# Transformer stack with mixed attention, routed experts, S5 and feed-forward layers

A Trainium2 kernel in raw Bass, and a series of changes to it. Each change is traced through the code, then its result is given.

The kernel keeps 256 token rows of 1024 features in the SBUF buffer `X` and runs the layers over it, with each engine's program written out separately and ordered by named semaphores. The sync engine streams weights into the six-slot `ring`, the PE multiplies into the eight banks of `ps`, ScalarE and the DVE evacuate the banks, and GpSimd builds SBUF tables. In the expert loop of `NE` = 16 passes the PE forms gate and up products in banks 0 to 3, transposes the routing weights `Gw` into bank 7, and writes the scattered result back to banks 0 to 3, from which the DVE adds it to `X`. Counting semaphores such as `expert_mm`, `sct_mm`, `scatter_mm` and `x_added` grow by a fixed amount per pass, so waits are affine in `e`. Order within one engine often comes from the `Chain` helper, which increments a private semaphore and waits for it.

## The inputs

The reference program's inputs, by name, type and shape:

~~~text
x: float32 [1, 256, 1024]
rel_bias: float32 [32, 8]
ln1_g: float32 [1, 1024]
w_in: float32 [1, 1024, 1440]
a_q_norm_g: float32 [1, 64]
a_k_norm_g: float32 [1, 64]
a_sink: float32 [1, 8]
cq_norm_g: float32 [1, 384]
w_qb: float32 [1, 384, 768]
ckv_norm_g: float32 [1, 256]
w_kvb: float32 [1, 256, 1024]
b_qn_g: float32 [1, 64]
b_qr_g: float32 [1, 32]
b_kn_g: float32 [1, 64]
b_kr_g: float32 [1, 32]
out_a_g: float32 [1, 512]
out_b_g: float32 [1, 512]
w_o: float32 [1, 1024, 1024]
ln2_g: float32 [1, 1024]
w_router: float32 [1, 1024, 16]
w_gate: float32 [1, 16, 1024, 1024]
w_up: float32 [1, 16, 1024, 1024]
w_down: float32 [1, 16, 1024, 1024]
c_2: float32 [1, 1024]
norm_g_2: float32 [2, 2, 1024]
ada_w_2: float32 [2, 2, 1024, 3072]
ada_b_2: float32 [2, 2, 3072]
s5_w_in_2: float32 [1, 1024, 1024]
s5_lam_re_2: float32 [1, 64, 64]
s5_lam_im_2: float32 [1, 64, 64]
s5_log_dt_2: float32 [1, 64]
s5_b_re_2: float32 [1, 64, 64, 16]
s5_b_im_2: float32 [1, 64, 64, 16]
s5_c_re_2: float32 [1, 64, 16, 64]
s5_c_im_2: float32 [1, 64, 16, 64]
s5_d_2: float32 [1, 1024]
s5_w_glu_2: float32 [1, 1024, 1024]
s5_w_out_2: float32 [1, 1024, 1024]
fox_w_in_2: float32 [1, 1024, 3088]
fox_b_f_2: float32 [1, 16]
fox_w_out_2: float32 [1, 1024, 1024]
ffn_w_up_2: float32 [2, 1024, 5632]
ffn_conv_w_2: float32 [2, 3, 2816]
ffn_conv_b_2: float32 [2, 2816]
ffn_w_down_2: float32 [2, 2816, 1024]
final_g_2: float32 [1024]
~~~

## The kernel

This version passes the check below. Parts that the changes do not touch are left out, as marked.

~~~python
from contextlib import ExitStack
import concourse.bass as bass
import numpy as np
from concourse import mybir
F32 = mybir.dt.float32
ALU = mybir.AluOpType
ACT = mybir.ActivationFunctionType
AX = mybir.AxisListType
ds = bass.ds
P = 128
D = 1024
T = 256
NT = T // P
NC = D // P
EPS = 1e-6
NEG = -1e30
PI = 3.1415925
TURN = (6.28125, 8117 / 2 ** 22, 2 * np.pi - 6.28125 - 8117 / 2 ** 22)
MAGIC = 1.5 * 2 ** 23
BANK = 512
AH, AKV, AD = 8, 2, 64
WINDOW = 128
BUCKETS, MAX_DISTANCE = 32, 128
BH, QL, KVL, NOPE, ROPE, VD = 8, 384, 256, 64, 32, 64
BQ = NOPE + ROPE
Z_K, Z_V, Z_CQ = 512, 640, 768
Z_CKV = Z_CQ + QL
Z_KR = Z_CKV + KVL
Z_W = Z_KR + ROPE
Z_COLS = [(0, 512), (512, 512), (1024, Z_W - 1024)]
LINE = 2 * T - 1
NE, FF = 16, 1024
CAP = 2 * T // NE
S5G, S5C, S5P = 64, 16, 64
PAIRS = S5G // 2
TB = 16
FH, FD = 16, 64
DFF = 2816
NF = DFF // P
LAYERS = 4
SLOTS = 6
SLOT = 4096
ADA_STEPS = LAYERS * 6
COLS = {}
def _layout():
    at = 0
    for name, n in [("ln1", 8), ("ln2", 8), ("cq", 3), ("ckv", 2), ("outg", 8), ("norm", 32), ("s5d", 8),
                    ("convw", 2 * 3 * NF), ("convb", 2 * NF), ("adab", LAYERS * 24), ("c", 8), ("lre", PAIRS),
                    ("lim", PAIRS), ("ldt", PAIRS), ("bf", 1)]:
        COLS[name] = (at, n)
        at += n
    COLS["all"] = (0, at)
_layout()
ROWS = {"aq": (0, 64), "ak": (64, 64), "qn": (128, 64), "qr": (192, 32), "kn": (224, 64), "kr": (288, 32),
        "sink": (320, 8), "all": (0, 328)}
CONST = {"ident": (0, 128), "anti": (128, 128), "mask": (256, 256), "sel4": (512, 32), "sel1": (544, 1),
# ... lines 57 to 60 left out
    def part(name):
        a, n = CONST[name]
        return k[:, a:a + n]
# ... lines 64 to 129 left out
ADA_AT = [3, 3, 2, 2, 2, 2, 2, 8]
assert sum(ADA_AT) == ADA_STEPS
def build(nc, x, cons, cols, rows, relb, wrt, wff, bf16z, w_in, w_qb, w_kvb, w_o, w_gate, w_up, w_down, ada_w,
          s5_in, s5_glu, s5_out, bpad, craw, fox_in, fox_out, up0, dn0, up1, dn1, final_g, out):
    order, slot_of, nth_of, before = weight_plan()
    line_dram = nc.dram_tensor("bias_line", [AH, BANK], F32).ap()
    with ExitStack() as ctx:
        def sb(name, shape, dt=F32):
            return ctx.enter_context(nc.sbuf_tensor(name, shape, dt))
        sems = {}
        def S(name):
            if name not in sems:
                sems[name] = ctx.enter_context(nc.semaphore(name))
            return sems[name]
        ps = ctx.enter_context(nc.psum_tensor("ps", [P, 8, BANK], F32))
        ring = sb("ring", [P, SLOTS, SLOT])
        X = sb("X", [P, NT, D])
        XN = sb("XN", [P, NT, D])
        HT = sb("HT", [P, NC, T])
# ... lines 149 to 162 left out
        WN = 18560
        W = sb("W", [P, WN])
        def carve(*sizes):
            at, parts = 0, []
            for n in sizes:
                parts.append(W[:, at:at + n])
                at += n
            assert at <= WN, at
            return parts
        def K(name, rows_=P):
            a, n = CONST[name]
            return kc[0:rows_, a:a + n]
        def C(name, i=0):
            a, n = COLS[name]
            assert i < n
            return pc[:, a + i:a + i + 1]
        def CC(name):
            a, n = COLS[name]
            return pc[:, a:a + n]
        def R(name):
            a, n = ROWS[name]
            return pr[:, a:a + n]
# ... lines 185 to 195 left out
        PT = PT_.rearrange("p (b n) -> p b n", b=2)
# ... lines 197 to 200 left out
        cT = HTf[:, 0:5 * T].rearrange("p (c t) -> p c t", c=5)
        Pex = HTf.rearrange("p (h k) -> p h k", h=8)
        ss13 = sb("ss13", [P, NT, 13])
        rs13 = sb("rs13", [P, NT, 13])
# ... lines 205 to 208 left out
        UNITS = 8
# ... lines 210 to 230 left out
        sk = sk_.rearrange("p (k n) -> p k n", k=6)
        lg = sb("lg", [P, NT, NE])
        aff = sb("aff", [P, NT, NE])
        posT = sb("posT", [P, NT, NE])
        rmx = sb("rmx", [P, 4, NT])
        m8 = sb("m8", [NE, 8])
        mag = sb("mag", [P, PAIRS])
        (_, _, uT_, Bst_, Cst_, E_, et_, tu_, w_, g_, o_) = carve(
# ... lines 239 to 243 left out
        E = E_.rearrange("p (s k t) -> p s k t", s=4, k=2)
# ... lines 245 to 251 left out
        apd = ap_.rearrange("p (b t) -> p b t", b=2)
        cv = cv_.rearrange("p (b t) -> p b t", b=2)
        sl = sl_.rearrange("p (b t) -> p b t", b=2)
        gg = gg_.rearrange("p (b t) -> p b t", b=2)
        (GBx, fqT_, fkT_, fv_, nf_, ft_, PT2_) = carve(D, NC * T, NC * T, NT * D, FH * 384, 4 * T, 2 * BANK)
        fqT = fqT_.rearrange("p (c t) -> p c t", c=NC)
        fkT = fkT_.rearrange("p (c t) -> p c t", c=NC)
        fv = fv_.rearrange("p (t n) -> p t n", t=NT)
        nf = nf_.rearrange("p (h j) -> p h j", h=FH)
        ft = ft_.rearrange("p (k t) -> p k t", k=4)
        PT2 = PT2_.rearrange("p (b n) -> p b n", b=2)
        Fc = sb("Fc", [P, NT, FH])
        filled_sem = [S(f"slot{i}_filled") for i in range(SLOTS)]
        N_PARAMS = 7
        FOX_U = [(0, 0), (0, 1), (1, 0), (1, 1)]
        def fox_scores(h, n):
            o = (h // 2 % 2) * T
            return ps[:, 2 * (h % 2) + h // 4, o:o + n]
        class Chain:
            def __init__(self, eng, name):
                self.eng, self.sem, self.n, self.i, self.per, self.m = eng, S(name), 0, None, 0, 0
            def __call__(self, ins):
                ins.then_inc(self.sem, 1)
                if self.i is None:
                    self.n += 1
                    self.eng.wait_ge(self.sem, self.n)
                else:
                    self.m += 1
                    self.eng.wait_ge(self.sem, self.i * self.per + (self.n + self.m))
            def enter(self, i, per):
                self.i, self.per, self.m = i, per, 0
            def leave(self, times):
                assert self.m == self.per, (self.m, self.per)
                self.n += times * self.per
                self.i = None
        block = ctx.enter_context(nc.Block())
        @block.sync
        def _(sp):
            sp.dma_start(X[:, :, :], x.rearrange("b (t p) d -> p (b t) d", p=P)).then_inc(S("x_loaded"), 16)
            def begin(name, i):
                if before[name, i]:
                    sem, value = released(*before[name, i])
                    sp.wait_ge(S(sem), value)
                return slot_of[name, i]
            def load(s, n, src):
                dst = ring[:, s, 0:n]
                if len(src.shape) == 3:
                    dst = dst.rearrange("p (c n) -> p c n", c=src.shape[1])
                sp.dma_start(dst, src).then_inc(filled_sem[s], 16)
            def columns(w, i):
                return w.rearrange("(c p) n -> p c n", p=P)[:, :, BANK * i:BANK * i + BANK]
            expert_src = [w[0].rearrange("e (c p) n -> p (e c) n", p=P) for w in (w_gate, w_up, w_down)]
            def expert(e, first):
                for j in range(SLOTS):
                    if first:
                        s = begin("expert", j)
                    else:
                        s = slot_of["expert", j]
                        sp.wait_ge(S("expert_mm"), e * SLOTS + (j + 1 - SLOTS))
                    load(s, SLOT, expert_src[j // 2][:, ds(e * NC + 4 * (j % 2), 4), :])
# ... lines 312 to 320 left out
            for name, i in order:
# ... lines 322 to 334 left out
                elif name == "expert" and i == 0:
                    expert(0, True)
                    with sp.Fori(1, NE) as e:
                        expert(e, False)
                elif name == "s5":
# ... lines 340 to 355 left out
        def _(pe):
            def filled(name, i, more=0):
                s = slot_of[name, i]
                pe.wait_ge(filled_sem[s], more * 16 + 16 * (nth_of[name, i] + 1))
                return ring[:, s, :]
            def mm(o, l, r, a, z_, **kw):
                return pe.matmul(o, l, r, start=a, stop=z_, skip_group_check=True, **kw)
            def turn(k):
# ... lines 364 to 373 left out
            def ht_ready(k):
                pe.wait_ge(S("ht_act"), k + 1)
                pe.wait_ge(S("ht_dve"), k + 1)
# ... lines 377 to 392 left out
            def ada(k):
                for n in range(ada_done[0], ada_done[0] + ADA_AT[k]):
                    ada_step(n)
                ada_done[0] += ADA_AT[k]
            def rows_by_columns(name, i, lhs, banks, sem):
                w = filled(name, i).rearrange("p (c n) -> p c n", c=NC)
                for t in range(NT):
                    for c in range(NC):
                        last = mm(ps[:, banks[t], :], lhs[:, c, t * P:t * P + P], w[:, c, :], c == 0, c == NC - 1)
                    last.then_inc(S(sem), 1)
            def features(name, i, rhs, banks, sem):
                w = filled(name, i).rearrange("p (c n) -> p c n", c=NC)
                for f in range(4):
                    for c in range(NC):
                        last = mm(ps[:, banks[f // 2], (f % 2) * T:(f % 2) * T + T], w[:, c, f * P:f * P + P],
                                  rhs[:, c, :], c == 0, c == NC - 1)
                    if f % 2:
                        last.then_inc(S(sem), 1)
            def gate_rows(layer, banks):
                for c in range(NC):
                    last = mm(ps[:, banks[c // 4], (c % 4) * P:(c % 4) * P + P],
                              mod[:, layer, 16 + c:17 + c].to_broadcast([P, P]), ident, True, True)
                last.then_inc(S("gate_mm"), 1)
            pe.wait_ge(S("params"), 16 * N_PARAMS)
            mm(ps[0:AH, 6, 0:LINE], rb[:, :], K("onehot", BUCKETS + 1), True, True).then_inc(S("line_mm"), 1)
            turn(0)
            ht_ready(0)
            for n, (_, w) in enumerate(Z_COLS):
                wz = filled("w_in", n).rearrange("p (c n) -> p c n", c=NC)
                for t in range(NT):
                    for c in range(NC):
                        last = mm(ps[:, 2 * n + t, 0:w], HT[:, c, t * P:t * P + P], wz[:, c, 0:w], c == 0, c == 7)
                    last.then_inc(S("z_mm"), 1)
            ada(0)
# ... lines 427 to 453 left out
            for t in range(NT):
                for n in range(2):
                    for c in range(3):
                        last = mm(ps[:, 2 * t + n, 0:384], cT[:, c, t * P:t * P + P],
                                  wq[:, c, 384 * n:384 * n + 384], c == 0, c == 2)
                    last.then_inc(S("qkv_mm"), 1)
            wk = filled("qkvb", 1)[:, 0:2 * 1024].rearrange("p (c n) -> p c n", c=2)
            pe.wait_ge(S("ka_copied"), 1)
            for t in range(NT):
                for n in range(2):
                    if t == 1 and n == 1:
                        pe.wait_ge(S("qkv_copied"), 1)
                    for c in range(2):
                        last = mm(ps[:, (4, 5, 6, 0)[2 * t + n], :], cT[:, 3 + c, t * P:t * P + P],
                                  wk[:, c, BANK * n:BANK * n + BANK], c == 0, c == 1)
                    last.then_inc(S("qkv_mm"), 1)
# ... lines 470 to 483 left out
            def scores(u):
                if u < 4:
                    t = u % 2
                    for h in range(8):
                        o = ps[:, h // 2, (h % 2) * T:(h % 2) * T + T]
                        if u < 2:
                            mm(o, qTa[0:AD, h, t * P:t * P + P], kTa[0:AD, h // 4, :], True, False)
                            last = mm(o, K("anti"), Lb[:, h, P * (1 - t):P * (1 - t) + T], False, True)
                        else:
                            last = mm(o, qTb[0:BQ, h, t * P:t * P + P], kTb[0:BQ, h, :], True, True)
                else:
                    t, half = FOX_U[u - 4]
                    n = P * (t + 1)
                    for h in range(8):
                        f, r = (8 * half + h) // 2, h % 2
                        last = mm(fox_scores(h, n),
                                  fqT[64 * r:64 * r + 64, f, t * P:t * P + P], fkT[64 * r:64 * r + 64, f, 0:n],
                                  True, True)
                last.then_inc(S("scores_mm"), 1)
            def key_tiles(u):
                return 1 if u >= 4 and FOX_U[u - 4][0] == 0 else 2
            def turn_probs(u, j):
                g = 4 * u + j
                pe.wait_ge(S("exp_done"), 8 * u + 2 * j + 2)
                if g >= 2:
                    pe.wait_ge(S("pt_copied"), g - 1)
                for h in range(2):
                    for kb in range(key_tiles(u)):
                        o = (2 * h + kb) * P
                        last = pe.transpose(ps[:, 4 + j % 2, o:o + P], Pex[:, 2 * j + h, kb * P:kb * P + P], ident)
                last.then_inc(S("pt_turned"), 1)
            def outputs(u, j):
# ... lines 516 to 520 left out
                nk = key_tiles(u)
                for hh in range(2):
                    h = 2 * j + hh
                    for kb in range(nk):
                        if u < 2:
# ... lines 526 to 528 left out
                        else:
                            a = 512 * FOX_U[u - 4][1] + 64 * h
                            v = fv[:, kb, a:a + 64]
                        o = (2 * hh + kb) * P
                        last = mm(ps[:, 6, 64 * h:64 * h + 64], pt[:, j % 2, o:o + P], v, kb == 0, kb == nk - 1)
                last.then_inc(S("pv_mm"), 1)
            def attention(u0, between):
# ... lines 536 to 556 left out
            for t in range(NT):
                for c in range(NC):
                    last = mm(ps[:, 4, t * NE:t * NE + NE], HT[:, c, t * P:t * P + P], wr[:, c, :], c == 0, c == 7)
            last.then_inc(S("logits_mm"), 1)
            pe.wait_ge(S("aff_ready"), 1)
            for t in range(NT):
                last = pe.transpose(ps[0:NE, 5, t * P:t * P + P], aff[:, t, :], ident)
            last.then_inc(S("aff_turned"), 1)
            ada(7)
            pe.wait_ge(S("pos_ready"), 1)
            for t in range(NT):
                last = pe.transpose(ps[:, 6, t * NE:t * NE + NE], aft[0:NE, 5, t * P:t * P + P],
                                    K("ident")[0:NE, 0:NE])
            last.then_inc(S("pos_turned"), 1)
            pe.wait_ge(S("gall_ready"), 1)
            for c in range(NC):
                if c == 7:
                    pe.wait_ge(S("xe_copied"), 1)
                for t in range(NT):
                    last = mm(ps[:, c % 7, :], XN[:, t, c * P:c * P + P], Gall[:, t, :], t == 0, t == 1)
                last.then_inc(S("xe_mm"), 1)
            pe.wait_ge(S("xe_copied"), 8)
            pe.wait_ge(S("ada_kept"), ADA_STEPS)
            with pe.Fori(0, NE) as e:
                def grouped(j, lhs, bank, first):
                    w = filled("expert", j, e).rearrange("p (c n) -> p c n", c=4)
                    for n in range(2):
                        for c in range(4):
                            last = mm(ps[32 * c:32 * c + 32, bank + n, :], lhs[:, c, :],
                                      w[:, c, BANK * n:BANK * n + BANK], first, not first,
                                      tile_position=(0, 32 * c))
                    last.then_inc(S("expert_mm"), 1)
                pe.wait_ge(S("xe_ready"), e + 1)
                pe.wait_ge(S("x_added"), e * 4 + 4)
                for j in range(4):
                    grouped(j, xe[:, 4 * (j % 2):4 * (j % 2) + 4, :], 2 * (j // 2), j % 2 == 0)
                pe.wait_ge(S("gw_ready"), e + 1)
                for t in range(NT):
                    last = pe.transpose(ps[:, 7, t * P:t * P + P], Gw[:, t, :], ident)
                last.then_inc(S("sct_mm"), 1)
                for s_, (src, sem) in enumerate(((Gs, "g_copied"), (Us, "u_copied"))):
                    pe.wait_ge(S(sem), e + 1)
                    for f in range(NC):
                        last = mm(ps[:, 4, s_ * T + f * CAP:s_ * T + f * CAP + CAP], src[:, f * P:f * P + P],
                                  K("sel4"), True, True)
                last.then_inc(S("sum_mm"), 1)
                pe.wait_ge(S("act_ready"), e + 1)
                for j in range(4, 6):
                    grouped(j, aT[:, 4 * (j % 2):4 * (j % 2) + 4, :], 5, j == 4)
                pe.wait_ge(S("y0_copied"), e + 1)
                pe.wait_ge(S("y1_copied"), e + 1)
                pe.wait_ge(S("sct_copied"), e + 1)
                for n in range(2):
                    for t in range(NT):
                        mm(ps[:, 2 * n + t, :], ScT[:, t * P:t * P + P], Ys[:, BANK * n:BANK * n + BANK],
                           True, True).then_inc(S("scatter_mm"), 1)
            turn(3)
# ... lines 614 to 617 left out
            def bu(i, b, q):
                if q == 0:
                    pe.wait_ge(S(f"bst{b}_loaded"), i * 16 + 16)
                for k in range(2):
                    last = mm(ps[:, q, k * T:k * T + T], Bst[:, b, k, q, :],
                              uT[:, ds(i * 2 + b, 1), :].rearrange("p a t -> p (a t)"), True, True)
                last.then_inc(S("bu_mm"), 1)
            def cy(i, b, q):
                if q == 0:
                    pe.wait_ge(S("cst_ready"), i * 2 + (b + 1))
                pe.wait_ge(S("rot_out"), i * 8 + (4 * b + q + 1))
                for k, (c, s_) in enumerate(((0, 0), (2, 1), (2, 2), (1, 3))):
                    last = mm(ps[32 * q:32 * q + 32, 4 + b, 0:T], Cst[:, b, q, c, :], ov[:, q, s_, :], k == 0,
                              k == 3, tile_position=(0, 32 * q))
                last.then_inc(S("cy_mm"), 1)
            def s5_tiles(i, ahead):
                for b in range(2):
                    for q in range(4):
                        cy(i, b, q)
                        if b == 0:
                            bu(i, 1, q)
                        elif ahead:
                            bu(i + 1, 0, q)
# ... lines 641 to 654 left out
            def ffn(k, turned):
# ... lines 656 to 658 left out
                for b in range(4, 8):
                    mm(ps[:, b, :], zb[0:1, 0:P], zb[0:1, :], True, False)
                def up(i, b, first=False):
                    w = filled(f"up{k}", b, i)[:, 0:2048].rearrange("p (a c n) -> p a c n", a=2, c=NC)
                    if not first:
                        pe.wait_ge(S("g_ready"), i * 2 + (NF * k + b - 1))
                    for a in range(2):
                        for c in range(NC):
                            last = mm(ps[:, b, a * T:a * T + T], w[:, a, c, :], HT[:, c, :], c == 0, c == NC - 1)
                    last.then_inc(S("up_mm"), 1)
                def down(i, b):
                    w = filled(f"down{k}", b, i)
                    pe.wait_ge(S("g_ready"), i * 2 + (NF * k + b + 1))
                    for n in range(2):
                        for t in range(NT):
                            last = mm(ps[:, 4 + 2 * n + t, :], gg[:, b, t * P:t * P + P],
                                      w[:, BANK * n:BANK * n + BANK], False, False)
                    last.then_inc(S("down_mm"), 1)
# ... lines 677 to 685 left out
                for b in range(4, 8):
                    mm(ps[:, b, :], zb[0:1, 0:P], zb[0:1, :], False, True).then_inc(S("ffn_mm"), 1)
            ffn(0, 4)
            turn(5)
# ... lines 690 to 726 left out
        def _(act):
# ... lines 728 to 735 left out
            def root(k):
                act.wait_ge(S("var_ready"), k + 1)
                act.activation(std[:, :], ss[:, :], ACT.Sqrt).then_inc(S("std_ready"), 1)
            def features_in(k, scale, bias):
                for c in range(4):
                    act.wait_ge(S("xn_turned"), 4 * k + c // 2 + 1)
                    last = act.activation(HT[:, c, :], ps[:, c // 2, (c % 2) * T:(c % 2) * T + T],
                                          ACT.Identity if bias else ACT.Copy,
                                          **({"bias": bias(c)} if bias else {}), scale=scale(c) if scale else 1.0)
                last.then_inc(S("ht_act"), 1)
            def ada_step(n):
                act.wait_ge(S("ada_mm"), n + 1)
                act.activation(adaS[:, n % 2, :], ps[:, 7, :], ACT.Copy).then_inc(S("ada_copied"), 1)
                act.wait_ge(S("ada_turned"), n + 1)
                act.activation(modraw[:, n // 6, 4 * (n % 6):4 * (n % 6) + 4], ps[:, 7, 0:4],
                               ACT.Copy).then_inc(S("ada_kept"), 1)
            ada_done = [0]
            def ada(k):
                for n in range(ada_done[0], ada_done[0] + ADA_AT[k]):
                    ada_step(n)
                ada_done[0] += ADA_AT[k]
# ... lines 757 to 843 left out
            with act.Fori(0, NE) as e:
                act.wait_ge(S("expert_mm"), e * 6 + 2)
                act.activation(Gs.rearrange("p (b n) -> p b n", b=2), ps[:, 0:2, :],
                               ACT.Copy).then_inc(S("g_copied"), 1)
                act.wait_ge(S("sct_mm"), e + 1)
                act.activation(ScT[:, :], ps[:, 7, 0:T], ACT.Copy).then_inc(S("sct_copied"), 1)
                act.wait_ge(S("sum_mm"), e + 1)
                act.activation(sT[:, :], ps[:, 4, 0:T], ACT.Silu).then_inc(S("silu_done"), 1)
                act.wait_ge(S("expert_mm"), e * 6 + 6)
                act.activation(Ys[:, 0:BANK], ps[:, 5, :], ACT.Copy).then_inc(S("y0_copied"), 1)
            def cst(i, b):
                for r in range(2):
                    for k, (part, sign) in enumerate(((0, 1.0), (1, -1.0), (0, -1.0))):
                        last = act.activation(Cst[64 * r:64 * r + 64, b, :, k, 16 * r:16 * r + 16],
                                              Ck[64 * r:64 * r + 64, ds(i * 8 + 4 * b, 4), part, :], ACT.Copy,
                                              scale=sign)
                last.then_inc(S("cst_ready"), 1)
            root(2)
            def bst(i, b):
                act.dma_start(Bst_[:, 1024 * b:1024 * b + 1024],
                              bpad[ds(i * 2 + b, 1)].rearrange("a p n -> p (a n)")
                              ).then_inc(S(f"bst{b}_loaded"), 16)
# ... lines 866 to 877 left out
            def y_out(i, b):
                act.wait_ge(S("cy_mm"), i * 8 + (4 * b + 4))
                act.activation(HT[:, ds(i * 2 + b, 1), :].rearrange("p a t -> p (a t)"), ps[:, 4 + b, 0:T],
                               ACT.Copy).then_inc(S("y_copied"), 1)
# ... lines 882 to 936 left out
        def _(pool):
            own = Chain(pool, "pool_own")
            tt = pool.tensor_tensor
            pool.wait_ge(S("s5a"), 4)
            for c_, s_ in ((Bc, Bs), (Ac, As)):
                own(pool.memset(c_[:, :, 0:1], 1.0))
                own(pool.memset(s_[:, :, 0:1], 0.0))
                if c_ is Bc:
                    own(pool.tensor_copy(c_[:, :, 1:2], tk[:, 6, :].unsqueeze(2)))
                    own(pool.tensor_copy(s_[:, :, 1:2], tk[:, 5, :].unsqueeze(2)))
                else:
                    own(pool.tensor_copy(c_[:, :, 1:2], tk[:, 10, :].unsqueeze(2)))
                    own(pool.tensor_copy(s_[:, :, 1:2], tk[:, 11, :].unsqueeze(2)))
                m = 1
                while m < TB:
# ... lines 952 to 958 left out
                    own(tt(a, fc, fs, ALU.mult))
                    own(pool.tensor_copy(nc_, b))
                    own(tt(ns_, a, a, ALU.add))
                    fc, fs = nc_, ns_
                    m *= 2
                    if m < TB:
                        bc, bs = (f.to_broadcast([P, PAIRS, m]) for f in (fc, fs))
                        lo = slice(0, m)
                        hi = slice(m, 2 * m)
                        t1 = ptmp_[:, 0:PAIRS * m].rearrange("p (r m) -> p r m", m=m)
                        own(tt(t1, s_[:, :, lo], bs, ALU.mult))
                        own(tt(c_[:, :, hi], c_[:, :, lo], bc, ALU.mult))
                        own(tt(c_[:, :, hi], c_[:, :, hi], t1, ALU.subtract))
                        own(tt(t1, s_[:, :, lo], bc, ALU.mult))
                        own(tt(s_[:, :, hi], c_[:, :, lo], bs, ALU.mult))
                        own(tt(s_[:, :, hi], s_[:, :, hi], t1, ALU.add))
            pool.wait_ge(S("xe_copied"), 8)
            pool.tensor_copy(xe[:, :, :], xeA[:, :, 0:CAP]).then_inc(S("xe_ready"), 1)
            with pool.Fori(1, NE) as e:
                pool.wait_ge(S("expert_mm"), e * 6 - 2)
                pool.tensor_copy(xe[:, :, :], xeA[:, :, ds(e * CAP, CAP)]).then_inc(S("xe_ready"), 1)
            pool.wait_ge(S("x_added"), 4 * NE + 4)
            pool.memset(Cst_, 0.0).then_inc(S("cst_zero"), 1)
            def table(pair, q, done, done_out=None):
                def a(x):
                    return x[:, ds(pair, 1), :].rearrange("p r m -> p (r m)").unsqueeze(2).to_broadcast([P, TB, TB])
                def b(x):
                    return x[:, ds(pair, 1), :].to_broadcast([P, TB, TB])
                def v(x):
                    return x.rearrange("p (a b) -> p a b", b=TB)
                if done is not None:
                    pool.wait_ge(S("e_ready"), done)
                if done_out is not None:
                    pool.wait_ge(S("rot_out"), done_out)
                tt(v(et[:, 0, :]), a(As), b(Bs), ALU.mult)
                tt(v(E[:, q, 0, :]), a(Ac), b(Bc), ALU.mult)
                tt(v(et[:, 1, :]), a(As), b(Bc), ALU.mult)
                own(tt(v(E[:, q, 1, :]), a(Ac), b(Bs), ALU.mult))
                tt(E[:, q, 0, :], E[:, q, 0, :], et[:, 0, :], ALU.subtract)
                tt(E[:, q, 1, :], E[:, q, 1, :], et[:, 1, :], ALU.add).then_inc(S("e_ready"), 1)
            def back(ct, q):
                pool.wait_ge(S("scan_done"), ct * 4 + (q + 1))
                for k in range(2):
                    last = tt(ov[:, q, 2 * k:2 * k + 2, :], E[:, q, k:k + 1, :].to_broadcast([P, 2, T]),
                              gv[:, q, :, :], ALU.mult)
                last.then_inc(S("rot_out"), 1)
            for q in range(4):
                table(q, q, q or None)
            with pool.Fori(0, NC - 1) as ct:
                own.enter(ct, 4)
                for q in range(4):
# ... lines 1010 to 1015 left out
        def _(v):
            own = Chain(v, "dve_own")
            tt, ts, stt = v.tensor_tensor, v.tensor_scalar, v.scalar_tensor_tensor
            def norm(k):
                for t in range(NT):
                    last = v.tensor_tensor_reduce(XN[:, t, :], X[:, t, :], X[:, t, :], 1.0, 0.0, ALU.mult, ALU.add,
                                                  ss[:, t:t + 1])
                own(last)
                ts(ss[:, :], ss[:, :], 1.0 / D, EPS, ALU.mult, ALU.add).then_inc(S("var_ready"), 1)
                v.wait_ge(S("std_ready"), k + 1)
                own(v.reciprocal(rs[:, :], std[:, :]))
            def normed(k):
                for t in range(NT):
                    last = ts(XN[:, t, :], X[:, t, :], rs[:, t:t + 1], None, ALU.mult)
                last.then_inc(S("xn_normed"), 1)
            def features_in(k, scale, bias):
                for c in range(4, 8):
                    v.wait_ge(S("xn_turned"), 4 * k + c // 2 + 1)
                    src = ps[:, c // 2, (c % 2) * T:(c % 2) * T + T]
                    if scale is None:
                        last = v.tensor_copy(HT[:, c, :], src)
                    elif bias is None:
                        last = ts(HT[:, c, :], src, scale(c), None, ALU.mult)
                    else:
                        last = ts(HT[:, c, :], src, scale(c), bias(c), ALU.mult, ALU.add)
                last.then_inc(S("ht_dve"), 1)
            def bcast(col, shape):
                return col.unsqueeze(2).to_broadcast(shape)
# ... lines 1044 to 1060 left out
            for t in range(NT):
# ... lines 1062 to 1064 left out
                ts(z[:, t, Z_CKV:Z_KR], z[:, t, Z_CKV:Z_KR], ss13[:, t, 11:12], None, ALU.mult)
                last = stt(z[:, t, Z_KR:Z_W], z[:, t, Z_KR:Z_W], ss13[:, t, 12:13], R("kr"), ALU.mult, ALU.mult)
            last.then_inc(S("zc_normed"), 1)
            v.wait_ge(S("zc_normed"), 1)
# ... lines 1069 to 1127 left out
                v.wait_ge(S("kb_turned"), g + 1)
                t, h = g // 2, 4 * (g % 2)
                v.tensor_copy(kTb[0:BQ, h:h + 4, t * P:t * P + P],
                              ps[0:BQ, (4 + g) % 7, :].rearrange("p (h t) -> p h t", h=4)
                              ).then_inc(S("kb_copied"), 1)
            def unit(u):
                fox = u >= 4
                t, half = FOX_U[u - 4] if fox else (u % 2, u // 2)
                n = P * (t + 1) if fox else T
                v.wait_ge(S("scores_mm"), u + 1)
                if fox:
                    if u > 4:
                        v.wait_ge(S("pt_turned"), 4 * u)
                    for h in range(8):
                        hh = 8 * half + h
                        last = stt(Pex[:, h, 0:n], fox_scores(h, n), Fc[:, t, hh:hh + 1],
                                   nf[:, hh, 0:T] if t else nf[:, hh, T:T + P], ALU.add, ALU.add)
                    own(last)
                    own(v.tensor_reduce(mx[:, u, :], Pex[:, :, 0:n], AX.X, ALU.max))
                else:
                    own(v.tensor_reduce(mx[:, u, :], ps[:, 0:4, :].rearrange("p b (h k) -> p (b h) k", h=2), AX.X,
                                        ALU.max))
                if u < 2:
                    own(tt(mx[:, u, :], mx[:, u, :], R("sink"), ALU.max))
                    tt(snk[:, u, :], R("sink"), mx[:, u, :], ALU.subtract)
                ts(ngm[:, u, :], mx[:, u, :], -(float(BQ) ** -0.5) if 2 <= u < 4 else -1.0, None,
                   ALU.mult).then_inc(S("max_ready"), 1)
                pt = PT2 if fox else PT
                for j in range(4):
                    g = 4 * u + j
                    v.wait_ge(S("pt_turned"), g + 1)
# ... lines 1159 to 1185 left out
                else:
                    own(v.tensor_copy(ss13[:, 0, 2:4], ss[:, :]))
            ts(ss13[:, 0, 0:4], ss13[:, 0, 0:4], 1.0 / BANK, EPS, ALU.mult, ALU.add).then_inc(S("o_var"), 1)
            v.wait_ge(S("o_std"), 1)
            own(v.reciprocal(ss13[:, 0, 0:4], rs13[:, 0, 0:4]))
            for half in range(2):
                for t in range(NT):
                    o = XN[:, t, BANK * half:BANK * half + BANK]
                    last = ts(o, o, ss13[:, 0, 2 * half + t:2 * half + t + 1], None, ALU.mult)
            last.then_inc(S("xn_normed"), 1)
            features_in(1, lambda c: C("outg", c), None)
            for i, b in enumerate((4, 5, 6, 0)):
                v.wait_ge(S("wo_mm"), i + 1)
                n, t = i // 2, i % 2
                xs = X[:, t, BANK * n:BANK * n + BANK]
                tt(xs, xs, ps[:, b, :], ALU.add).then_inc(S("x_added"), 1)
            v.wait_ge(S("x_added"), 4)
            norm(1)
            normed(2)
            features_in(2, lambda c: C("ln2", c), None)
            v.wait_ge(S("logits_mm"), 1)
            own(v.tensor_reduce(rmx[:, 0, :], ps[:, 4, 0:NT * NE].rearrange("p (t e) -> p t e", t=NT), AX.X, ALU.max))
            ts(rmx[:, 1, :], rmx[:, 0, :], -1.0, None, ALU.mult).then_inc(S("logit_max"), 1)
            v.wait_ge(S("logit_exp"), 2)
            own(v.reciprocal(rmx[:, 3, :], rmx[:, 2, :]))
            tt(aff[:, :, :], lg[:, :, :], bcast(rmx[:, 3, :], [P, NT, NE]), ALU.mult).then_inc(S("aff_ready"), 1)
            v.wait_ge(S("aff_turned"), 1)
            work, mask, ones_, cum, _, pos = (aft[0:NE, i, :] for i in range(6))
            v.memset(ones_, 1.0)
            own(v.tensor_copy(work, ps[0:NE, 5, 0:T]))
            for _r in range(CAP // 8):
                own(v.max(m8[:, :], work))
# ... lines 1218 to 1222 left out
            v.wait_ge(S("pos_turned"), 1)
            own(v.tensor_copy(posT[:, :, :], ps[:, 6, 0:NT * NE].rearrange("p (t e) -> p t e", t=NT)))
            for t in range(NT):
                last = tt(Gall[:, t, :].rearrange("p (e s) -> p e s", s=CAP),
                          K("slot")[:, 0:CAP].unsqueeze(1).to_broadcast([P, NE, CAP]),
                          bcast(posT[:, t, :], [P, NE, CAP]), ALU.is_equal)
            last.then_inc(S("gall_ready"), 1)
            v.wait_ge(S("ada_kept"), ADA_STEPS)
# ... lines 1231 to 1239 left out
            own(ts(turns, turns, MAGIC, None, ALU.subtract))
            own(stt(r, turns, -TURN[0], tk[:, 2, :], ALU.mult, ALU.add))
            own(stt(r, turns, -TURN[1], r, ALU.mult, ALU.add))
            own(stt(r, turns, -TURN[2], r, ALU.mult, ALU.add))
            own(ts(turns, r, PI, -2 * PI, ALU.is_gt, ALU.mult))
            own(tt(r, r, turns, ALU.add))
            own(ts(turns, r, -PI, 2 * PI, ALU.is_lt, ALU.mult))
            own(tt(r, r, turns, ALU.add))
            own(ts(r, r, PI, -PI, ALU.min, ALU.max))
            own(stt(tk[:, 4, :], r, -1.0, r, ALU.mult, ALU.max))
            ts(tk[:, 4, :], tk[:, 4, :], -1.0, PI / 2, ALU.mult, ALU.add).then_inc(S("s5_mul"), 1)
            v.wait_ge(S("s5a"), 4)
# ... lines 1252 to 1263 left out
            own(tt(kre, kre, den_, ALU.mult))
            own(tt(kim, lbi, lre, ALU.mult))
            own(tt(tmp, nre, lim, ALU.mult))
            own(tt(kim, kim, tmp, ALU.subtract))
            own(tt(kim, kim, den_, ALU.mult))
            v.wait_ge(S("c_loaded"), 16)
            kr_, ki_ = (bcast(x_, [P, PAIRS, S5C]) for x_ in (kre, kim))
            t0 = gall2.rearrange("p (r c) -> p r c", c=S5C)
            own(tt(Ck[:, :, 0, :], cr_[:, 0], kr_, ALU.mult))
            own(tt(t0, cr_[:, 1], ki_, ALU.mult))
            own(tt(Ck[:, :, 0, :], Ck[:, :, 0, :], t0, ALU.subtract))
            own(tt(Ck[:, :, 1, :], cr_[:, 0], ki_, ALU.mult))
            own(tt(t0, cr_[:, 1], kr_, ALU.mult))
            tt(Ck[:, :, 1, :], Ck[:, :, 1, :], t0, ALU.add).then_inc(S("ck_ready"), 1)
            with v.Fori(0, NE) as e:
                for t in range(NT):
                    last = ts(Gw[:, t, :], K("slot"), posT[:, t, ds(e, 1)], aff[:, t, ds(e, 1)], ALU.is_equal,
                              ALU.mult)
                last.then_inc(S("gw_ready"), 1)
                v.wait_ge(S("expert_mm"), e * 6 + 4)
                v.tensor_copy(Us.rearrange("p (b n) -> p b n", b=2), ps[:, 2:4, :]).then_inc(S("u_copied"), 1)
                v.wait_ge(S("silu_done"), e + 1)
                tt(aT_, sT, ps[:, 4, T:2 * T], ALU.mult).then_inc(S("act_ready"), 1)
                v.wait_ge(S("expert_mm"), e * 6 + 6)
                v.tensor_copy(Ys[:, BANK:D], ps[:, 6, :]).then_inc(S("y1_copied"), 1)
                v.wait_ge(S("x_added"), e * 4 + 4)
                for k in range(4):
                    v.wait_ge(S("scatter_mm"), e * 4 + (k + 1))
                    xs = X[:, k % 2, BANK * (k // 2):BANK * (k // 2) + BANK]
                    tt(xs, xs, ps[:, k, :], ALU.add).then_inc(S("x_added"), 1)
            def add_gated(gb, banks, sem, value):
                for i, b in enumerate(banks):
                    v.wait_ge(S(sem), value + i + 1)
                    n, t = i // 2, i % 2
                    cols_ = slice(BANK * n, BANK * n + BANK)
                    own(tt(XN[:, t, cols_], ps[:, b, :], gb[:, cols_], ALU.mult))
                    last = tt(X[:, t, cols_], X[:, t, cols_], XN[:, t, cols_], ALU.add)
                own(last)
            v.wait_ge(S("x_added"), 4 * NE + 4)
            norm(2)
            normed(3)
            features_in(3, lambda c: gsc[:, 0, c:c + 1], lambda c: mod[:, 0, c:c + 1])
            with v.Fori(0, NC) as ct:
                own.enter(ct, 8)
                for q in range(4):
                    v.wait_ge(S("bu_mm"), ct * 4 + (q + 1))
                    v.wait_ge(S("e_ready"), ct * 4 + (q + 1))
                    bank = ps[:, q, :].rearrange("p (k t) -> p k t", k=2)
                    tt(tu[:, 0:2, :], bank, E[:, q, 0:1, :].to_broadcast([P, 2, T]), ALU.mult)
                    own(tt(tu[:, 2:4, :], bank, E[:, q, 1:2, :].to_broadcast([P, 2, T]), ALU.mult))
                    tt(wv[:, 0, :], tu[:, 0, :], tu[:, 3, :], ALU.add)
                    own(tt(wv[:, 1, :], tu[:, 1, :], tu[:, 2, :], ALU.subtract))
                    decay = mag[:, ds(ct * 4 + q, 1)].to_broadcast([P, T])
                    v.tensor_tensor_scan(gv[:, q, 0, :], decay, wv[:, 0, :], 0.0, ALU.mult, ALU.add)
# ... lines 1318 to 1321 left out
            for c in range(NC):
                last = stt(HT[:, c, :], uT[:, c, :], C("s5d", c), HT[:, c, :], ALU.mult, ALU.add)
            last.then_inc(S("yd_ready"), 1)
            for j in range(4):
# ... lines 1326 to 1330 left out
            def ffn(k, turned, layer, roots):
# ... lines 1332 to 1337 left out
                with v.Fori(0, NF // 2) as i:
                    own.enter(i, 4)
                    for b in range(2):
                        def w(j):
                            return pc[:, ds(i * 2 + (cw + (3 * k + j) * NF + b), 1)]
                        v.wait_ge(S("a_copied"), i * 2 + (NF * k + b + 1))
                        own(ts(cv[:, b, :], apd[:, b, 0:T], w(0), pc[:, ds(i * 2 + (cb + k * NF + b), 1)],
                               ALU.mult, ALU.add))
                        own(stt(cv[:, b, :], apd[:, b, 1:1 + T], w(1), cv[:, b, :], ALU.mult, ALU.add))
                        stt(cv[:, b, :], apd[:, b, 2:2 + T], w(2), cv[:, b, :], ALU.mult, ALU.add
                            ).then_inc(S("conv_done"), 1)
                        v.wait_ge(S("conv_silu"), i * 2 + (NF * k + b + 1))
# ... lines 1350 to 1363 left out
            own(ts(f0, ps[0:FH, 4, 0:T], C("bf")[0:FH], None, ALU.add))
            stt(f1, f0, -1.0, f0, ALU.mult, ALU.max).then_inc(S("f_abs"), 1)
            v.memset(f3, 1.0)
            v.wait_ge(S("f_log"), 1)
            own(stt(f1, f0, 0.0, f2, ALU.min, ALU.subtract))
            own(v.tensor_tensor_scan(f0, f3, f1, 0.0, ALU.mult, ALU.add))
            ts(f1, f0, -1.0, None, ALU.mult).then_inc(S("F_ready"), 1)
            v.wait_ge(S("F_turned"), 1)
            own(v.tensor_copy(Fc[:, :, :], ps[:, 5, 0:NT * FH].rearrange("p (t h) -> p t h", t=NT)))
            for j in range(FH // 2):
                v.wait_ge(S("nf_mm"), j + 1)
# ... lines 1375 to 1388 left out
            for t in range(NT):
                stt(XN[:, t, :], X[:, t, :], rs[:, t:t + 1], fg, ALU.mult, ALU.mult).then_inc(S("final"), 1)
_OUTS = [((1, T, D), "float32")]
def kernel(**inputs):
# ... lines 1393 to 1395 left out
    def cols(x_):
        return np.ascontiguousarray(x_.reshape(-1, P).T)
    def pairs(x_):
        return x_.reshape(PAIRS, P).T
    def tiles(w):
        return np.ascontiguousarray(w.reshape(NC, P, -1).transpose(1, 0, 2))
# ... lines 1402 to 1436 left out
    for name, v_ in arrays.items():
        v_ = np.ascontiguousarray(v_)
        sent[f"in_{name}"] = v_
        args.append(nc.dram_tensor(f"in_{name}", v_.shape, mybir.dt.from_np(v_.dtype), kind="ExternalInput").ap())
    out = nc.dram_tensor("out", _OUTS[0][0], F32, kind="ExternalOutput").ap()
# ... lines 1442 to 1445 left out
~~~

## The check

Each version is built for the chip and then run in the instruction-level simulator with its race detector on. The run must end, and the outputs must be finite and agree with the reference within bounds. A version can fail by a data race (a PSUM bank conflict among them), a semaphore race, a deadlock, NaN or inf, wrong values, a read of memory that it has not written, or a refusal by the build. The simulator fills memory that was never written with NaN and refuses most reads of bytes that still belong to an earlier tile.

## Change 1, to the kernel above

~~~diff
--- before.py
+++ after.py
@@ -587,10 +587,11 @@
                                       tile_position=(0, 32 * c))
                     last.then_inc(S("expert_mm"), 1)
                 pe.wait_ge(S("xe_ready"), e + 1)
-                pe.wait_ge(S("x_added"), e * 4 + 4)
+                pe.wait_ge(S("x_added"), e * 4)
                 for j in range(4):
                     grouped(j, xe[:, 4 * (j % 2):4 * (j % 2) + 4, :], 2 * (j // 2), j % 2 == 0)
                 pe.wait_ge(S("gw_ready"), e + 1)
+                pe.wait_ge(S("sct_copied"), e)
                 for t in range(NT):
                     last = pe.transpose(ps[:, 7, t * P:t * P + P], Gw[:, t, :], ident)
                 last.then_inc(S("sct_mm"), 1)
@@ -977,7 +978,7 @@
             with pool.Fori(1, NE) as e:
                 pool.wait_ge(S("expert_mm"), e * 6 - 2)
                 pool.tensor_copy(xe[:, :, :], xeA[:, :, ds(e * CAP, CAP)]).then_inc(S("xe_ready"), 1)
-            pool.wait_ge(S("x_added"), 4 * NE + 4)
+            pool.wait_ge(S("x_added"), 4 * NE)
             pool.memset(Cst_, 0.0).then_inc(S("cst_zero"), 1)
             def table(pair, q, done, done_out=None):
                 def a(x):
@@ -1198,8 +1199,8 @@
                 v.wait_ge(S("wo_mm"), i + 1)
                 n, t = i // 2, i % 2
                 xs = X[:, t, BANK * n:BANK * n + BANK]
-                tt(xs, xs, ps[:, b, :], ALU.add).then_inc(S("x_added"), 1)
-            v.wait_ge(S("x_added"), 4)
+                last = tt(xs, xs, ps[:, b, :], ALU.add)
+            own(last)
             norm(1)
             normed(2)
             features_in(2, lambda c: C("ln2", c), None)
@@ -1286,7 +1287,7 @@
                 tt(aT_, sT, ps[:, 4, T:2 * T], ALU.mult).then_inc(S("act_ready"), 1)
                 v.wait_ge(S("expert_mm"), e * 6 + 6)
                 v.tensor_copy(Ys[:, BANK:D], ps[:, 6, :]).then_inc(S("y1_copied"), 1)
-                v.wait_ge(S("x_added"), e * 4 + 4)
+                v.wait_ge(S("x_added"), e * 4)
                 for k in range(4):
                     v.wait_ge(S("scatter_mm"), e * 4 + (k + 1))
                     xs = X[:, k % 2, BANK * (k // 2):BANK * (k // 2) + BANK]
@@ -1299,7 +1300,7 @@
                     own(tt(XN[:, t, cols_], ps[:, b, :], gb[:, cols_], ALU.mult))
                     last = tt(X[:, t, cols_], X[:, t, cols_], XN[:, t, cols_], ALU.add)
                 own(last)
-            v.wait_ge(S("x_added"), 4 * NE + 4)
+            v.wait_ge(S("x_added"), 4 * NE)
             norm(2)
             normed(3)
             features_in(3, lambda c: gsc[:, 0, c:c + 1], lambda c: mod[:, 0, c:c + 1])
~~~

The change drops the `x_added` increments from the four output-projection adds, orders those adds by `own(last)`, lowers the shown `x_added` thresholds by four, and adds a PE wait on `sct_copied`. Two things are to be checked: whether every remaining `x_added` wait matches a count made by the expert loop alone, and whether `own(last)` covers all four adds to `X` before `norm(1)` reads them.

After the diff, the printed increments of `x_added` are all on the DVE's scatter adds, four per pass of the expert loop. The count is 4e when experts 0 to e-1 are added, and 64 after 16 passes. The PE and the DVE wait for `e * 4`, which asks nothing of expert e, and the two waits after the loop ask for `4 * NE` = 64. The new `sct_copied` wait for `e` repeats a count the PE saw in pass e-1 at `pe.wait_ge(S("sct_copied"), e + 1)`, so it holds nobody up.

The four output-projection adds write four slices of `X` on one engine, and `own(last)` raises `dve_own` on the fourth and waits for it. The Trainium skill's page "VectorE: DVE Perf Modes" states that a semaphore or one intervening DVE op removes a stale read between two DVE ops. The fourth add has the semaphore and the first three stand ahead of it on the same engine, so its waited increment covers all four, and `norm(1)` is issued behind that wait. Bank 0, which the fourth add reads, is safe from the loop's writes as well: the PE passes `gall_ready`, raised later by the DVE, before the loop.

Verdict: it passes the check.

Result: the version passed the check.

## Change 2, on top of change 1

~~~diff
--- before.py
+++ after.py
@@ -587,7 +587,7 @@
                                       tile_position=(0, 32 * c))
                     last.then_inc(S("expert_mm"), 1)
                 pe.wait_ge(S("xe_ready"), e + 1)
-                pe.wait_ge(S("x_added"), e * 4)
+                pe.wait_ge(S("x_added"), e * 4 + 4)
                 for j in range(4):
                     grouped(j, xe[:, 4 * (j % 2):4 * (j % 2) + 4, :], 2 * (j // 2), j % 2 == 0)
                 pe.wait_ge(S("gw_ready"), e + 1)
~~~

The change raises the PE's `x_added` threshold at the top of each expert iteration from `e * 4` to `e * 4 + 4`. Two things are to be checked: whether `x_added` can reach `e * 4 + 4` without any scatter matmul that the PE issues after this wait, and whether the previous expert's reads of `ps` banks 0 to 3 finish before `grouped` writes them.

In the version it starts from, `x_added` is raised in the printed lines only by the scatter adds `tt(xs, xs, ps[:, k, :], ALU.add).then_inc(S("x_added"), 1)`, four per pass. At e = 0 the count is 0 and the PE now asks for 4 before its first `grouped` call. The DVE writes `Gw`, raises `gw_ready` to 1, and stops at `v.wait_ge(S("expert_mm"), e * 6 + 4)`, which asks for 4. `expert_mm` rises once per `grouped` call, and every such call stands after the PE's wait, so it stays 0.

The circle is closed: the PE needs four adds, the adds stand behind the DVE's `expert_mm` wait, and that wait needs four `grouped` calls from the PE. ScalarE (`expert_mm` 2), GpSimd (4) and the sync engine's first refill (1) wait on the same count.

For banks 0 to 3, expert e-1's four adds read each bank once and bring `x_added` to 4e. A wait for 4e + 4 includes those reads, so that place is safe, but no `grouped` matmul is ever issued. The kernel deadlocks in pass 0.

Verdict: it deadlocks.

Result: the version deadlocked.

~~~text
DeadlockException: Deadlock detected!
simulate(): machine quiescent with 7 timeline(s) still parked — deadlock:
  Core 0: PE waits for DVE, DVE waits for PE.
  The program has branches, so an instruction said to be still to come may never run.
  Core 0: PE is stuck at I-4576 (FusedRegOps, just before kernel.py:362): x_added (Sem163) is 0 and must be >= 4. DVE I-3914 (TensorTensor, kernel.py:1294) would add 1, but comes 6 instructions after I-3901, where DVE is stuck; 3 more instructions would add to it.
  Core 0: DVE is stuck at I-3901 (TensorCopy, kernel.py:1285): expert_mm (Sem111) is 0 and must be >= 4. PE I-1185 (Matmult, kernel.py:362) would add 1, but comes 8 instructions after I-4576, where PE is stuck; 5 more instructions would add to it.
[cut]
~~~

## Change 3, on top of change 1

~~~diff
--- before.py
+++ after.py
@@ -591,7 +591,6 @@
                 for j in range(4):
                     grouped(j, xe[:, 4 * (j % 2):4 * (j % 2) + 4, :], 2 * (j // 2), j % 2 == 0)
                 pe.wait_ge(S("gw_ready"), e + 1)
-                pe.wait_ge(S("sct_copied"), e)
                 for t in range(NT):
                     last = pe.transpose(ps[:, 7, t * P:t * P + P], Gw[:, t, :], ident)
                 last.then_inc(S("sct_mm"), 1)
@@ -1277,6 +1276,7 @@
             own(tt(t0, cr_[:, 1], kr_, ALU.mult))
             tt(Ck[:, :, 1, :], Ck[:, :, 1, :], t0, ALU.add).then_inc(S("ck_ready"), 1)
             with v.Fori(0, NE) as e:
+                v.wait_ge(S("sct_mm"), e)
                 for t in range(NT):
                     last = ts(Gw[:, t, :], K("slot"), posT[:, t, ds(e, 1)], aff[:, t, ds(e, 1)], ALU.is_equal,
                               ALU.mult)
~~~

The change removes the PE's `sct_copied` wait before the `Gw` transposes and adds a DVE wait for `sct_mm` to reach `e` before `Gw` is written. Two things are to be checked: whether the ScalarE copy of `ps` bank 7 into `ScT` is finished before the next expert's transposes write that bank, and whether `sct_mm` reaches `e` without needing the `Gw` about to be written.

ScalarE copies bank 7 with `act.activation(ScT[:, :], ps[:, 7, 0:T], ACT.Copy).then_inc(S("sct_copied"), 1)`, once per pass. In pass e-1 the PE executes `pe.wait_ge(S("sct_copied"), e + 1)`, which there asks for e, ahead of its scatter matmuls. The transposes of pass e come later in the same PE program. Copies 0 to e-1 are therefore finished before the PE writes bank 7 again, and the removed wait asked for exactly that count.

`sct_mm` is raised once per pass, on the second of the two transposes. The DVE's new wait in pass e asks for e, so it needs the transposes of passes 0 to e-1. Those read the `Gw` written in passes 0 to e-1 and were released by `gw_ready` values 1 to e, all raised before the DVE reaches this wait. At e = 0 it asks for 0. The DVE also ended pass e-1 on `scatter_mm` = 4e, and the PE issues those matmuls only after ScalarE's copy has seen `sct_mm` = e. The wait is met on arrival and no circle forms.

Verdict: it passes the check.

Result: the version passed the check.

## Change 4, to the kernel above

~~~diff
--- before.py
+++ after.py
@@ -1286,7 +1286,7 @@
                 tt(aT_, sT, ps[:, 4, T:2 * T], ALU.mult).then_inc(S("act_ready"), 1)
                 v.wait_ge(S("expert_mm"), e * 6 + 6)
                 v.tensor_copy(Ys[:, BANK:D], ps[:, 6, :]).then_inc(S("y1_copied"), 1)
-                v.wait_ge(S("x_added"), e * 4 + 4)
+                v.wait_ge(S("x_added"), e * 4)
                 for k in range(4):
                     v.wait_ge(S("scatter_mm"), e * 4 + (k + 1))
                     xs = X[:, k % 2, BANK * (k // 2):BANK * (k // 2) + BANK]
~~~

The change lowers the DVE's `x_added` threshold before the scatter adds from `e * 4 + 4` to `e * 4`, leaving the increments and the other waits alone. Two things are to be checked: whether the `scatter_mm` waits order each add to `X` after the previous expert's add to the same slice, and whether the final `x_added` wait covers the last expert's adds before `norm(2)`.

The PE still opens pass e with `pe.wait_ge(S("x_added"), e * 4 + 4)`. Here the output-projection adds contribute 4 to `x_added` and each expert 4 more, so that count means every add of experts 0 to e-1 is complete. The scatter matmuls of pass e are issued later in the same PE program, and they raise `scatter_mm` from 4e to 4e + 4. Each DVE add of pass e waits for `e * 4 + (k + 1)`, a value that exists only after the PE has seen `x_added` at 4e + 4. Within a pass, `k % 2` and `k // 2` select four different slices of `X`, so the earlier writer of any slice belongs to an earlier pass. For e = 0 it is an output-projection add, which the DVE itself awaited with `v.wait_ge(S("x_added"), 4)`.

The line before `norm(2)` still asks for `4 * NE + 4` = 68. The increments number 4 + 16 * 4 = 68, so the last add of the last expert is included before `X` is read. The lowered threshold of 4e is below a count already reached, so it cannot block.

Verdict: it passes the check.

Result: the version passed the check.

## Change 5, on top of change 3

~~~diff
--- before.py
+++ after.py
@@ -264,9 +264,6 @@
         filled_sem = [S(f"slot{i}_filled") for i in range(SLOTS)]
         N_PARAMS = 7
         FOX_U = [(0, 0), (0, 1), (1, 0), (1, 1)]
-        def fox_scores(h, n):
-            o = (h // 2 % 2) * T
-            return ps[:, 2 * (h % 2) + h // 4, o:o + n]
         class Chain:
             def __init__(self, eng, name):
                 self.eng, self.sem, self.n, self.i, self.per, self.m = eng, S(name), 0, None, 0, 0
@@ -496,7 +493,7 @@
                     n = P * (t + 1)
                     for h in range(8):
                         f, r = (8 * half + h) // 2, h % 2
-                        last = mm(fox_scores(h, n),
+                        last = mm(ps[:, h // 2, (h % 2) * T:(h % 2) * T + n],
                                   fqT[64 * r:64 * r + 64, f, t * P:t * P + P], fkT[64 * r:64 * r + 64, f, 0:n],
                                   True, True)
                 last.then_inc(S("scores_mm"), 1)
@@ -591,6 +588,7 @@
                 for j in range(4):
                     grouped(j, xe[:, 4 * (j % 2):4 * (j % 2) + 4, :], 2 * (j // 2), j % 2 == 0)
                 pe.wait_ge(S("gw_ready"), e + 1)
+                pe.wait_ge(S("sct_copied"), e)
                 for t in range(NT):
                     last = pe.transpose(ps[:, 7, t * P:t * P + P], Gw[:, t, :], ident)
                 last.then_inc(S("sct_mm"), 1)
@@ -1140,7 +1138,7 @@
                         v.wait_ge(S("pt_turned"), 4 * u)
                     for h in range(8):
                         hh = 8 * half + h
-                        last = stt(Pex[:, h, 0:n], fox_scores(h, n), Fc[:, t, hh:hh + 1],
+                        last = stt(Pex[:, h, 0:n], ps[:, h // 2, (h % 2) * T:(h % 2) * T + n], Fc[:, t, hh:hh + 1],
                                    nf[:, hh, 0:T] if t else nf[:, hh, T:T + P], ALU.add, ALU.add)
                     own(last)
                     own(v.tensor_reduce(mx[:, u, :], Pex[:, :, 0:n], AX.X, ALU.max))
~~~

The change replaces `fox_scores` with a layout that puts heads `2j` and `2j + 1` in one `ps` bank, and restores the PE's `sct_copied` wait. Two things are to be checked: whether matmuls reading partitions 0–63 and 64–127 of `fqT` and `fkT` never write one bank at the same time, and whether `unit` reads each head's scores where `scores` wrote them.

For `u >= 4`, `scores` takes head h's operands from partitions starting at `64 * r` with `r = h % 2`. Even heads therefore use one 64-row tile of the PE array and odd heads the other. The new output `ps[:, h // 2, (h % 2) * T:(h % 2) * T + n]` sends heads 0 and 1 to the same bank. The first such unit is u = 4, where `FOX_U[0]` is (0, 0) and n = 128: head 0 writes columns 0 to 127 of bank 0 and head 1 columns 256 to 383 of bank 0, both on all 128 partitions.

Only the last of the eight matmuls increments a semaphore, and no wait stands between heads 0 and 1. The Trainium skill's page "PSUM — Partial Sum Buffer" states that matmuls from different row tiles of one tiling mode writing one bank and quadrant collide unless software orders them. Disjoint columns do not help, so head 1 breaks the rule against head 0.

`unit` reads with the same expression and the same n, so the addresses agree. The restored `sct_copied` wait asks for a count seen one pass earlier. The fault is the unordered pair of writes to bank 0.

Verdict: it fails with a data race.

Result: the version failed with a data race.

~~~text
PsumBankConflict: PSUM bank conflict (core 0): PE WRITE(ps) and the earlier PE WRITE(ps) both use PSUM bank 0, partitions 0-31, and nothing orders them: the earlier instruction is PE instruction #2882 and engine PE is only synchronized with PE instructions through #2881. PSUM collision: two Tensor Engine matmuls from different row tiles (stationary operands at SBUF partitions 0 and 64, tiling mode 64x128) write the same PSUM bank quadrant (partitions 0-127 and 0-127) without ordering. The PE array runs different row tiles of one tiling mode concurrently; on trn2 this is NRT error 1004 (PSUM_COLLISION) at 4 or more fp32 columns per matmul and silently wrong sums at 1-2 columns. Order the two with a semaphore wait, or put them on different banks. (neuron-cc's scheduler fences such pairs, in a pass concourse does not run; Tile serializes the accesses to each PSUM bank.)
[cut]
~~~
